# A change to a kernel

A Trainium2 kernel in Tile for eight cores. Each change is traced through the code before it is run; then its result is given, and at the end why.

## The inputs

From the reference program:

~~~python
D_MODEL = 1024
BATCH = 1
SEQ = 512
DEPTH = 1
GRID_W = 64
CTX_LEN = 256
N_FOURIER_GROUPS = 4
FOURIER_GROUP = 128
D_FOURIER = N_FOURIER_GROUPS * FOURIER_GROUP
D_RNN = D_MODEL
N_RNN_HEADS = 8
RNN_HEAD = D_RNN // N_RNN_HEADS
CONV_W = 4
CONV_LEFT = 2
LRU_C = 8.0
N_DIRS = 2
COL_F = D_FOURIER
COL_X = COL_F + D_RNN
COL_G = COL_X + D_RNN
COL_A = COL_G + D_MODEL
D_IN = COL_A + D_MODEL
N_EXPERTS = 16
CAPACITY_FACTOR = 2
D_EXPERT = 1536
N_MOD = 6
EPS = 1e-6
POS_MAX_PERIOD = 10000.0
kernel_name = 'hybrid_fourier_rglru_ec_moe_dit'
_drawn_inputs = setup_float32
def setup_float32(seed: int = 0) -> dict:
    key = jax.random.key(0)
    ks = jax.random.split(key, 24)
    f32 = jnp.float32
    def nrm(k, shape, fan_in):
        return jax.random.normal(k, shape, f32) * (fan_in ** -0.5)
    u = jax.random.uniform(ks[10], (DEPTH, N_DIRS, D_RNN), f32, 0.9, 0.999)
    s = u ** (1.0 / LRU_C)
    lru_lambda = jnp.log(s) - jnp.log1p(-s)
    return {
        'x': jax.random.normal(ks[0], (BATCH, SEQ, D_MODEL), f32),
        'c': jax.random.normal(ks[1], (BATCH, D_MODEL), f32),
        'ctx': jax.random.normal(ks[2], (BATCH, CTX_LEN, D_MODEL), f32),
        'c_ctx': jax.random.normal(ks[3], (D_MODEL,), f32),
        'w_ada': nrm(ks[4], (DEPTH, D_MODEL, N_MOD * D_MODEL), D_MODEL),
        'b_ada': 0.01 * jax.random.normal(ks[5], (DEPTH, N_MOD * D_MODEL), f32),
        'norm1_g': 1.0 + 0.02 * jax.random.normal(ks[6], (DEPTH, D_MODEL), f32),
        'norm2_g': 1.0 + 0.02 * jax.random.normal(ks[7], (DEPTH, D_MODEL), f32),
        'w_in': nrm(ks[8], (DEPTH, D_MODEL, D_IN), D_MODEL),
        'w_four': nrm(ks[9], (DEPTH, D_FOURIER, D_MODEL), D_FOURIER),
        'conv_w': nrm(ks[11], (DEPTH, CONV_W, D_RNN), CONV_W),
        'conv_b': 0.01 * jax.random.normal(ks[12], (DEPTH, D_RNN), f32),
        'lru_lambda': lru_lambda,
        'lru_wa': nrm(ks[13], (DEPTH, N_DIRS, N_RNN_HEADS, RNN_HEAD, RNN_HEAD), RNN_HEAD),
        'lru_ba': 0.01 * jax.random.normal(ks[14], (DEPTH, N_DIRS, D_RNN), f32),
        'lru_wi': nrm(ks[15], (DEPTH, N_DIRS, N_RNN_HEADS, RNN_HEAD, RNN_HEAD), RNN_HEAD),
        'lru_bi': 0.01 * jax.random.normal(ks[16], (DEPTH, N_DIRS, D_RNN), f32),
        'w_lru': nrm(ks[17], (DEPTH, D_RNN, D_MODEL), D_RNN),
        'w_out': nrm(ks[18], (DEPTH, D_MODEL, D_MODEL), D_MODEL),
        'w_router': nrm(ks[19], (DEPTH, D_MODEL, N_EXPERTS), D_MODEL),
        'w_gate_e': nrm(ks[20], (DEPTH, N_EXPERTS, D_MODEL, D_EXPERT), D_MODEL),
        'w_up_e': nrm(ks[21], (DEPTH, N_EXPERTS, D_MODEL, D_EXPERT), D_MODEL),
        'w_down_e': nrm(ks[22], (DEPTH, N_EXPERTS, D_EXPERT, D_MODEL), D_EXPERT),
        'final_g': 1.0 + 0.02 * jax.random.normal(ks[23], (D_MODEL,), f32),
    }
def setup_float32(seed=0):
    import zlib
    import numpy as np
    out = dict(_drawn_inputs(seed))
    spreads = {}
    factors = {'norm2_g': 5.38, 'conv_b': 3.648, 'lru_ba': 8.0, 'lru_bi': 8.0, 'final_g': 2.96}
    for name, (base, spread) in spreads.items():
        noise = np.random.default_rng([zlib.crc32(name.encode()), seed]).standard_normal(out[name].shape)
        drawn = base * np.exp(spread * noise) if base else spread * noise
        out[name] = __import__('jax').numpy.asarray(drawn.astype(out[name].dtype))
    for name, factor in factors.items():
        out[name] = (out[name] * factor).astype(out[name].dtype)
    return out
def setup_inputs():
    return {k: jnp.asarray(v).astype(jnp.bfloat16) for k, v in setup_float32(0).items()}
~~~

## The kernel

This version passes the check below. Parts that the changes do not touch are left out, as marked.

~~~python
import math
import numpy as np
import ml_dtypes
from concourse import mybir
import concourse.bass as bass
F32 = mybir.dt.float32
F32R = mybir.dt.float32r
BF = mybir.dt.bfloat16
F16 = mybir.dt.float16
ALU = mybir.AluOpType
AF = mybir.ActivationFunctionType
AX = mybir.AxisListType
G8 = [list(range(8))]
R8 = ("core_a", "core_b", "hbm")
DUMP = None
REC = None
WARM1 = 3
OFFS = {"crow": 8192, "w_ada": 24576, "identb": 206624, "rows2": 90112, "x_sb": 69632, "pk16": 123904, "rows": 82944, "ones": 202784, "epst": 210656,
    "onef": 201760, "wsrc": 190464, "ag1": 81920, "ag2": 196608, "fall": 77824, "qha": 36864, "qla": 45056, "ya": 53248, "la": 174080, "sqa": 210496,
    "x2a": 0, "w_oc": 155648, "cs": 8224, "ce": 8256, "chl": 190368, "am1": 83328, "pkb": 140288, "gate": 210688, "wz_x": 157696, "ctx_sb": 94208, "mask":
    191488, "lamc": 190048, "wai": 105472, "wz_f": 98304, "wz_g": 103424, "dtf": 186368, "wz_gf": 161792, "wz_gr": 182272, "wr8": 116736, "w_or": 176128,
    "w_four": 195584, "w_lru": 172032, "cols": 203040, "mhalf": 210720, "mod1": 83200, "AA": 189984, "wzr_x": 134144, "sq": 61440, "h": 8192, "BB": 83328,
    "bhl": 190240, "zp0": 187904, "zp1": 197632, "idf": 202272, "dg": 138240, "cjunk": 88064, "cssq": 110592, "wzr_f": 178176, "wzr_g": 106496, "war":
    192512, "dft_c": 163840, "wzr_gf": 126976, "wzr_gr": 167936, "cst": 209952, "dgc": 154624, "hc": 146432, "spb": 194560, "spa": 190432, "rsl": 184320,
    "dft_t": 61440, "wg00": 164864, "wg01": 120832, "wg02": 84992, "wg03": 81920, "wg04": 91136, "wg05": 100352, "wg06": 88064, "wg07": 143360, "zb":
    190304, "zt": 159744, "sA": 210752, "hba": 190400, "posrs": 210240, "poscs": 189984, "xs": 198688, "ztf": 152576, "ur": 134144, "wu00": 131072,
    "wu01": 110592, "wu02": 113664, "wu03": 94208, "wu04": 97280, "wu05": 103424, "fz": 199712, "thr0": 203552, "a0": 146432, "om0": 149504, "thr1":
    206880, "a1": 69632, "om1": 72704, "ztg": 75776, "ti0": 178176, "ti1": 192512, "am2": 157696, "h0": 186368, "gcs": 106496, "ge": 27648, "h1": 24576,
    "fmy": 32768, "wu06": 158720, "wu07": 137216, "wg10": 152576, "wg11": 134144, "wg12": 149504, "wg13": 161792, "wg14": 146432, "wg15": 65536, "wg16":
    71680, "wg17": 128000, "wd00": 106496, "q": 29696, "qh": 31744, "ql": 20480, "hzb": 22016, "zt_gf": 14336, "th_gf": 18432, "zt_gr": 10240, "th_gr":
    8192, "worT": 12288, "wr": 24576, "xsl": 16384, "mod2": 194816, "g1h": 25408, "A2": 197632, "awr": 21504, "gwr": 24832, "gwrb": 23552, "tmpb": 22016,
    "tmpc": 24064, "awrs": 25344, "slc": 25440, "dd": 22528, "y": 14336, "bcb": 189440, "wos": 10240, "wd01": 116736, "wd02": 123904, "wd03": 40960,
    "wd04": 77824, "wd05": 61440, "wu10": 68608, "wu11": 140288, "wu12": 74752, "lx": 18432, "y2": 20480, "yb": 19456, "vv": 18688, "bwr": 22528, "lp":
    8192, "junk": 194560, "sqp": 8448, "x2b": 18432, "lg": 16384, "x2f": 177152, "rs2": 196992, "mx": 16896, "sc": 16640, "sm": 16928, "so": 197024,
    "wu13": 155648, "wu14": 53248, "wu15": 167936, "wu16": 171008, "wu17": 56320, "cmp": 45056, "rsum": 197088, "rk": 197056, "pg": 192512, "xg": 179200,
    "wd10": 34816, "wd11": 16384, "wd12": 28672, "wd13": 22528, "sg00": 194944, "hid": 174080, "sob": 197120, "p01": 193536, "sg01": 195968, "pct": 45056,
    "gs": 47232, "pcta": 8192, "oa": 181248, "sq3a0": 47104, "sq3a1": 47168, "x3a0": 59392, "x3a1": 185344, "x3a2": 187392, "x3a3": 183296, "sg02": 46080,
    "oT": 0, "sg10": 3072, "sg11": 2048, "sg12": 4096, "os_": 2048, "x3": 16384, "sq3": 19456, "x3g": 18432, "rs3": 19488, "of": 0}
def input_shard_spec():
    return {
        "c": (None, R8),
        "c_ctx": (R8,),
        "w_ada": (None, R8, None),
        "w_four": (None, None, R8),
        "conv_w": (None, None, R8),
        "conv_b": (None, R8),
        "lru_lambda": (None, None, R8),
        "lru_ba": (None, None, R8),
        "lru_bi": (None, None, R8),
        "lru_wa": (None, None, R8, None, None),
        "lru_wi": (None, None, R8, None, None),
        "w_lru": (None, None, R8),
        "w_gate_e": (None, R8, None, None),
        "w_up_e": (None, R8, None, None),
        "w_down_e": (None, R8, None, None),
    }
def _hilo(a):
    hi = a.astype(ml_dtypes.bfloat16)
    lo = (a - hi.astype(np.float32)).astype(ml_dtypes.bfloat16)
    return hi, lo
def _tables():
    f = np.exp(-math.log(10000.0) * np.arange(256, dtype=np.float32) / 256).astype(np.float32)
    def emb(n):
        ang = (np.arange(n, dtype=np.float32)[:, None] * f).astype(np.float32)
        return np.concatenate([np.sin(ang), np.cos(ang)], -1).astype(np.float32)
# ... lines 66 to 69 left out
    selr = np.tile((np.arange(8)[:, None] == (t // 64)[None]), (2, 1)).astype(bf)
    posc = np.concatenate(_hilo(emb(64)), 0)
    tab["pk16"] = np.concatenate([selr, posr], 1)
    tab["pkb"] = posc
    ang = 2 * np.pi * ((t[:, None] * t[None]) % 512) / 512
    c5, s5 = np.cos(ang) / np.sqrt(512), -np.sin(ang) / np.sqrt(512)
    dft_t = np.concatenate([c5[:128].reshape(128, 2, 256), s5[:128].reshape(128, 2, 256)], 2).transpose(1, 0, 2).astype(np.float16).reshape(2, 128, 512)
    i = np.arange(128)
    a1 = 2 * np.pi * ((i[:, None] * i[None]) % 128) / 128
    dft_c = np.concatenate([np.cos(a1), np.sin(a1)], 1) / np.sqrt(128)
    dft_c = np.tile(dft_c.astype(np.float16)[None], (2, 1, 1))
    tab["dft_t"] = np.concatenate([dft_t, dft_c], 2)
    return tab
def kernel(tc, ins, outs):
    nc = tc.nc
    V, S, P, T, D = nc.vector, nc.scalar, nc.gpsimd, nc.tensor, nc.sync
# ... lines 86 to 88 left out
    def dump(name, ap):
        if DUMP is not None:
            DUMP(nc, name, ap)
    with tc.sbuf_pool(name="pp", bufs=1) as pool, tc.psum_pool(name="ps", bufs=1) as psp, tc.manual_schedule():
        def sb(name, shape, dt=F32):
            if REC is not None:
                return REC(name, shape, dt, pool.tile(shape, dt, name=name, offset=0))
            return pool.tile(shape, dt, name=name, offset=OFFS[name])
        def ps(name, bank, shape=(128, 512), dt=F32):
            return psp.tile(list(shape), dt, name=name, offset=2048 * bank)
        def dma(eng, o, i):
            return eng.dma_start(out=o, in_=i)
        def bc(ap, shape):
            return ap.to_broadcast(shape)
        crow = sb("crow", [128, 2], BF)
        w_ada = sb("w_ada", [128, 6144], BF)
        S.dma_start(out=crow[:, 0:1], in_=ins["c"].rearrange("o (p a) -> (o p) a", a=1), allow_slow_non_contiguous=True)
        for i in range(2):
            dma(D, w_ada[:, 1024 * i:1024 * (i + 1)], ins["w_ada"][0][:, 1024 * i:1024 * (i + 1)])
        S.dma_start(out=crow[:, 1:2], in_=ins["c_ctx"].rearrange("(p a) -> p a", a=1), allow_slow_non_contiguous=True)
        S.preload_act_table_set("natural_log_exp_and_others")
        identb_t = sb("identb", [128, 128], BF)
        identb = lambda: identb_t[:]
        V.memset(identb_t[:], 0.0)
        P.affine_select(out=identb_t[:], in_=identb_t[:], compare_op=ALU.not_equal, fill=1.0, base=0, pattern=[[-1, 128]], channel_multiplier=1)
        rows = sb("rows", [64, 128], BF)
        rows2 = sb("rows2", [64, 128], BF)
        V.memset(rows2[:], 0.0)
        lamc = sb("lamc", [128, 2], BF)
        x_sb = sb("x_sb", [128, 4, 1024], BF)
        pk16 = sb("pk16", [16, 1536], BF)
        pkb = sb("pkb", [128, 1536], BF)
        for i in range(4):
            xd = dma(D, x_sb[:, i], ins["x"][0][128 * i:128 * (i + 1), :])
            if i == 1:
                pkb_i = xd
            if i == 0:
                dma(D, pk16[:, 0:1024], tabs["pk16"][:, :])
        pkb_d = lambda: dma(D, pkb[:, 512:1024], tabs["pkb"][:, :])
        dma(P, rows[48:56, :], ins["norm1_g"].rearrange("o (a b) -> (o a) b", b=128))
        dma(P, rows[0:48, :], ins["b_ada"].rearrange("o (a b) -> (o a) b", b=128))
        dma(P, rows[56:64, :], ins["norm2_g"].rearrange("o (a b) -> (o a) b", b=128))
        ones = sb("ones", [128, 128], BF)
        V.memset(ones[:], 1.0)
        epst = sb("epst", [128, 1])
        V.memset(epst[:], 1e-6)
        onef = sb("onef", [128, 128])
        V.memset(onef[:], 1.0)
        wsrc = sb("wsrc", [128, 512], BF)
        V.memset(wsrc[:], 0.0)
        def warm(n, bank=7, cols=512):
            j = ps("warm", bank)
            for _ in range(n):
                T.matmul(j[:, 0:cols], ones[:], wsrc[:, 0:cols], start=True, stop=True)
        def gate_pe(ap, n, bank):
            j = ps("warm", bank)
            T.matmul(j[0:ap.shape[1], 0:4], ap, ap[:, 0:4], start=True, stop=True)
            warm(n, bank)
        AGP = "R p f -> S p R f"
        ag1 = sb("ag1", [128, 8, 32])
        ag2 = sb("ag2", [128, 8, 32])
        fall = sb("fall", [128, 8, 256], F16)
        qha = sb("qha", [128, 8, 512], BF)
        qla = sb("qla", [128, 8, 512], BF)
        ya = sb("ya", [128, 8, 512], BF)
        la = sb("la", [128, 8, 64])
        sqa = sb("sqa", [128, 9, 4])
        x2a = sb("x2a", [128, 8, 512], BF)
        w_oc = sb("w_oc", [128, 8, 128], BF)
# ... lines 158 to 160 left out
        def send(dst, src, sem, pat=AGP, **kw):
            cc.remote_dma_broadcast_einops(dst, src, remote_sem=sem, repeat=pat, **kw)
        def recv(dst, sem):
            cc.wait_inc(sem, 16, acquire=[dst])
        warm(9)
        cs = sb("cs", [128, 2])
        ce = sb("ce", [128, 2])
# ... lines 168 to 170 left out
        spa = sb("spa", [128, 2])
        spb = sb("spb", [128, 2])
        sA = sb("sA", [128, 2])
        hba = sb("hba", [128, 4])
# ... lines 175 to 177 left out
        chl = sb("chl", [128, 2, 2], BF)
# ... lines 179 to 183 left out
        am1 = sb("am1", [128, 16, 2])
# ... lines 185 to 189 left out
        gate = sb("gate", [128, 1])
# ... lines 191 to 193 left out
        wz = {}
        offs = {"x": pid * 128 + 512, "f": (pid // 2) * 128, "g": pid * 128 + 1536, "gf": pid * 128 + 2560, "gr": pid * 128 + 3584}
        def load_wz(nm):
            wz[nm] = sb("wz_" + nm, [128, 8, 128], BF)
            n = 4 if nm == "x" else 8
            return [dma(D, wz[nm][:, i:i + n], w_in[:, i:i + n, bass.ds(offs[nm], 128)]) for i in range(0, 8, n)][0]
        pkb_d()
        lx_i = load_wz("x")
        if True:
            tc.add_manual_dep(lx_i.ins, pkb_i.ins.name, mybir.DependencyInfo(mybir.DependencyClass.Sync, mybir.DependencyReason.DATA), reason="after the ada exchange")
        ctx_sb = sb("ctx_sb", [128, 2, 1024], BF)
        for i in range(2):
            dma(D, ctx_sb[:, i], ins["ctx"][0][128 * i:128 * (i + 1), :])
        idf = sb("idf", [128, 128])
        cst = sb("cst", [128, 68])
        identf = lambda: idf[:]
        mask = sb("mask", [128, 512], BF)
        V.memset(pk16[:, 1024:1536], 0.0)
        V.memset(pkb[:, 0:512], 0.0)
        D.dma_start(out=lamc[:], in_=ins["lru_lambda"][0].rearrange("d p -> p d"), allow_slow_non_contiguous=True)
        wai = sb("wai", [128, 4, 128], BF)
        for d in range(2):
            dma(D, wai[:, 2 * d], ins["lru_wa"][0, d, 0])
            dma(D, wai[:, 2 * d + 1], ins["lru_wi"][0, d, 0])
        load_wz("f")
        load_wz("g")
        dtf = sb("dtf", [128, 3, 256], F16)
        dma(D, dtf[:].rearrange("p c t -> p (c t)"), tabs["dft_t"].rearrange("h p a -> h p a")[bass.ds(pid % 2, 1)].rearrange("h p a -> (h p) a"))
        dma(D, rows2[8:12, :], ins["conv_w"][0])
        dma(D, rows2[12:13, :], ins["conv_b"][:, :])
        dma(D, rows2[15:17, :], ins["lru_ba"][0])
        dma(D, rows2[17:19, :], ins["lru_bi"][0])
        dma(D, rows2[0:8, :], ins["final_g"].rearrange("(a b) -> a b", b=128))
        load_wz("gf")
        load_wz("gr")
        dma(D, w_ada[:, 2048:6144], ins["w_ada"][0][:, 2048:6144])
        posrs = sb("posrs", [16, 128], BF)
        poscs = sb("poscs", [128, 128], BF)
        wr = sb("wr", [128, 8, 16], BF)
        wr8 = sb("wr8", [8, 2048], BF)
        dma(D, wr8[:], ins["w_router"][0].rearrange("(k p) e -> k (p e)", p=128))
        w_or = sb("w_or", [128, 1024], BF)
        dma(D, w_or[:], ins["w_out"][0][bass.ds(pid * 128, 128), :])
        w_four = sb("w_four", [128, 4, 128], BF)
        dma(D, w_four[:], ins["w_four"][0].rearrange("(k p) e -> p k e", p=128))
        w_lru = sb("w_lru", [128, 8, 128], BF)
        dma(D, w_lru[:], ins["w_lru"][0].rearrange("(p k) e -> p k e", p=128))
        wts, wq = {}, []
        for e, nm in ((0, "g"), (0, "u"), (1, "g"), (0, "d"), (1, "u"), (1, "d")):
            for k in range((6, 4)[e] if nm == "d" else 8):
                wq.append((e, nm, k))
        wdma = []
        def wload(n, pace=4):
            for _ in range(min(n, len(wq))):
                e, nm, k = wq.pop(0)
                if nm == "d" and e == 1:
                    t = sb(f"w{nm}{e}{k}", [128, 12, 256], BF)
                    src = ins["w_down_e"][0, e].rearrange("(f p) d -> p f d", p=128)[:, :, 256 * k:256 * (k + 1)]
                    m, n = 12, 3
                elif nm == "d":
                    t = sb(f"w{nm}{e}{k}", [128, 2, 1024], BF)
                    src = ins["w_down_e"][0, e, 256 * k:256 * (k + 1), :].rearrange("(k p) d -> p k d", p=128)
                    m, n = 2, 2
                else:
                    t = sb(f"w{nm}{e}{k}", [128, 1536], BF)
                    src = ins["w_gate_e" if nm == "g" else "w_up_e"][0, e, 128 * k:128 * (k + 1), :]
                    m, n = 1536, 2
                for h in range(n):
                    sl_ = slice(h * m // n, (h + 1) * m // n)
                    i = dma(D, t[:, sl_], src[:, sl_])
                    if len(wdma) >= pace:
                        tc.add_manual_dep(i.ins, wdma[-pace].ins.name, mybir.DependencyInfo(mybir.DependencyClass.Sync, mybir.DependencyReason.DATA), reason="pace")
                    wdma.append(i)
                wts[e, nm, k] = t
        def xt(k, fill=(0, 0, 0)):
            p = ps(f"xt{k}", k % 4)
            pt, st = (pk16[:, 512:1024], pk16[:, 0:512]) if k < 4 else (pkb[:, 512:1024], pkb[:, 1024:1536])
            kk = k % 4
            T.matmul(p[:], pt[:, 128 * kk:128 * (kk + 1)], st, start=True, stop=False)
            for i in range(4):
                T.matmul(p[:, 128 * i:128 * (i + 1)], x_sb[:, i, 128 * k:128 * (k + 1)], identb(), start=False, stop=(i == 3))
                if i < 3:
                    warm(fill[i])
            return p
        def cxt(k2):
            p = ps(f"cxt{k2}", k2)
            for kk in range(2):
                for i in range(2):
                    for h in range(2):
                        T.matmul(p[:, 256 * kk + 128 * i:256 * kk + 128 * (i + 1)], ctx_sb[:, i, 128 * (2 * k2 + kk):128 * (2 * k2 + kk + 1)], dgc[:, i, h], start=(h == 0), stop=(h == 1))
            return p
        warm(3, cols=256)
        rt_ps = ps("rt_ps", 5, (128, 128))
        T.matmul(rt_ps[:, 0:64], rows[:], identb_t[0:64, 0:64], start=True, stop=True)
        xts = [xt(0, (2, 3, 1))]
        cols = sb("cols", [128, 128])
        V.tensor_copy(cols[:, 0:64], rt_ps[:, 0:64])
        xts += [xt(1)]
        xts += [xt(2), xt(3)]
        warm(2)
        cjunk = sb("cjunk", [128, 1024], BF)
        cssq = sb("cssq", [128, 2])
        dgc = sb("dgc", [128, 2, 2, 128], BF)
        mhalf = sb("mhalf", [128, 4])
        V.memset(mhalf[:], -0.5)
        V.memset(sqa[:, 8], 1024e-6)
        xs = sb("xs", [128, 4, 128], BF)
        mod1 = sb("mod1", [128, 16, 2])
        V.tensor_reduce(mod1[:].rearrange("p a b -> p (a b)"), ag1[:].rearrange("p r f -> p f r"), AX.X, ALU.add)
        AA = sb("AA", [128, 2, 8])
        BB = sb("BB", [128, 2, 8])
        for n in range(2):
            V.scalar_tensor_tensor(AA[:, n], mod1[:, 8:16, n], 1.0, cols[:, 8:16], ALU.add, ALU.add)
            V.tensor_tensor(AA[:, n], AA[:, n], cols[:, 48:56], ALU.mult)
        h = sb("h", [128, 8, 512], F32R)
        hc = sb("hc", [128, 8, 256], F32R)
        sq = sb("sq", [128, 8, 512], BF)
        ssq = ps("ssq", 4)
        zx = ps("zx", 6)
        zxc = ps("zxc", 7, (128, 256))
        rsl = sb("rsl", [128, 512])
        zp0 = sb("zp0", [128, 516], F32R)
        zp1 = sb("zp1", [128, 260], F32R)
        dg = sb("dg", [128, 4, 128], F32R)
        war = sb("war", [128, 4, 128], F32R)
        dft_c = sb("dft_c", [128, 256], F32R)
        dft_t = sb("dft_t", [128, 8, 256], F32R)
        wzr = {nm: sb("wzr_" + nm, [128, 8, 128], F32R) for nm in ("x", "f", "g", "gf", "gr")}
        def square(k):
            S.activation(sq[:, k], xts[k][:], AF.Square)
        def csquare(i):
            S.activation(cjunk[:], ctx_sb[:, i], AF.Square, accum_out=cssq[:, i:i + 1])
        def zmm1(p, nm, k, hh):
            T.matmul(p, wzr[nm][:, k], hh[:, k], start=(k == 0), stop=(k == 7))
        P.tensor_copy(wzr["x"][:, 0:4], wz["x"][:, 0:4])
        P.tensor_copy(wzr["x"][:, 4:8], wz["x"][:, 4:8])
        P.memset(mask[:], 1.0)
        P.affine_select(out=mask[:, 0:128], in_=mask[:, 0:128], compare_op=ALU.is_gt, fill=0.0, base=0, pattern=[[1, 128]], channel_multiplier=-1)
        square(0)
        square(1)
        square(2)
        square(3)
        cts = {}
        for k in range(8):
            if k == 3:
                csquare(0)
                csquare(1)
            if 3 <= k < 7:
                square(k + 1)
            if k == 6:
                S.activation(h[:, k], xts[k][:], AF.Copy, scale=AA[:, 0, k:k + 1])
            else:
                V.tensor_scalar(h[:, k], xts[k][:], AA[:, 0, k:k + 1], None, ALU.mult)
            if k == 1:
                bhl = sb("bhl", [128, 8, 2, 2], BF)
                for n in range(2):
                    V.tensor_tensor(BB[:, n], mod1[:, 0:8, n], cols[:, 0:8], ALU.add)
                    V.tensor_copy(bhl[:, :, n, 0], BB[:, n])
                    V.tensor_tensor(bhl[:, :, n, 1], BB[:, n], bhl[:, :, n, 0], ALU.subtract)
            if k == 2:
                P.tensor_scalar(zp0[:, 0:2], onef[:, 0:2], 0.0, None, ALU.mult)
                P.tensor_scalar(zp0[:, 514:516], onef[:, 0:2], 0.0, None, ALU.mult)
                P.tensor_scalar(zp1[:, 0:2], onef[:, 0:2], 0.0, None, ALU.mult)
                P.tensor_scalar(zp1[:, 258:260], onef[:, 0:2], 0.0, None, ALU.mult)
                P.tensor_copy(idf[:], identb_t[:])
            if k == 3:
                V.tensor_scalar(cssq[:], cssq[:], 1.0 / 1024, 1e-6, ALU.mult, ALU.add)
                P.tensor_tensor(cssq[:], cssq[:], mhalf[:, 0:2], ALU.pow)
            if k == 4:
                for i in range(2):
                    V.tensor_scalar(dgc[:, i, 0], identb(), cssq[:, i:i + 1], None, ALU.mult)
                    V.scalar_tensor_tensor(dgc[:, i, 1], identb(), cssq[:, i:i + 1], dgc[:, i, 0], ALU.mult, ALU.subtract)
            zmm1(zx[:], "x", k, h)
            T.matmul(ssq[:], ones[:], sq[:, k], start=(k == 0), stop=(k == 7))
            if k < 4:
                xts.append(xt(k + 4))
            elif k > 4:
                cts[k - 5] = cxt(k - 5)
        P.tensor_copy(wzr["f"][:], wz["f"][:])
        T.matmul(rt_ps[:, 64:128], rows2[:], identb_t[0:64, 0:64], start=True, stop=True)
        V.tensor_copy(cols[:, 64:128], rt_ps[:, 64:128])
        for kd in range(4):
            P.tensor_scalar(dg[:, kd], identf(), cols[:, 72 + kd:73 + kd], None, ALU.mult)
        P.tensor_copy(wzr["g"][:], wz["g"][:])
        P.tensor_copy(war[:], wai[:])
        P.tensor_copy(dft_c[:], dtf[:, 2])
        P.tensor_copy(wzr["gf"][:], wz["gf"][:])
        P.tensor_copy(wzr["gr"][:], wz["gr"][:])
        P.iota(cst[:, 0:64], pattern=[[1, 64]], base=0, channel_multiplier=0, allow_small_or_imprecise_dtypes=True)
        P.iota(cst[:, 64:68], pattern=[[-128, 4]], base=511, channel_multiplier=-1, allow_small_or_imprecise_dtypes=True)
        cc.remote_dma_broadcast_einops(w_oc[:], w_or[:], remote_sem=smw, rearrange="R p (S f) -> S p R f")
        S.activation(rsl[:], ssq[:], AF.Ln, bias=epst[:], scale=1.0 / 1024)
        S.activation(rsl[:], rsl[:], AF.Exp, scale=-0.5)
        for k in range(8):
            if k == 2:
                cts[3] = cxt(3)
            src = cts[k // 2][:, 256 * (k % 2):256 * (k % 2) + 256]
            if k == 5:
                S.activation(hc[:, k], src, AF.Copy, scale=AA[:, 1, k:k + 1])
            else:
                V.tensor_scalar(hc[:, k], src, AA[:, 1, k:k + 1], None, ALU.mult)
            zmm1(zxc[:], "x", k, hc)
            if k == 5:
                V.tensor_scalar(spb[:], lamc[:], -1.0, None, ALU.mult)
                V.tensor_tensor(spa[:], lamc[:], spb[:], ALU.min)
                S.activation(spa[:], spa[:], AF.Exp)
                S.activation(spa[:], spa[:], AF.Ln, bias=1.0)
        dq = dft_t[:].rearrange("p (c a) (t m) -> p c a t m", c=2, m=4)
        bq = dtf[:, 0:2].rearrange("p c (t m) -> p c t m", m=4)
        def turns(a):
            if a == 0:
                V.tensor_copy(dft_t[:].rearrange("p (c a) t -> p c a t", c=2)[:, :, 0], dtf[:, 0:2])
            for m in range(4 if a else 0):
                turn = a * m % 4
                if turn % 2 == 0:
                    V.tensor_scalar(dq[:, :, a, :, m], bq[:, :, :, m], (1.0, 0, -1.0)[turn], None, ALU.mult)
                else:
                    sg_ = 1.0 if turn == 1 else -1.0
                    V.tensor_scalar(dq[:, 0, a, :, m], bq[:, 1, :, m], sg_, None, ALU.mult)
                    V.tensor_scalar(dq[:, 1, a, :, m], bq[:, 0, :, m], -sg_, None, ALU.mult)
        zb = sb("zb", [128, 5, 2])
        zbp = {}
        def zbias(nms, bank):
            t = zbp[nms[0]] = ps("zb_ps" + nms[0], bank, (128, len(nms), 4))
            for c, nm in enumerate(nms):
                for k in range(8):
                    T.matmul(t[:, c], wz[nm][:, k], bhl[:, k].rearrange("p a b -> p (a b)"), start=(k == 0), stop=(k == 7))
        def zbred(ci, nm, n=1):
            V.tensor_reduce(zb[:, ci:ci + n], zbp[nm][:].rearrange("p c (n h) -> p c n h", h=2), AX.X, ALU.add)
        def zmm(p, nm, ks=range(8)):
            for k in ks:
                zmm1(p[:], nm, k, h)
        wload(8, 6)
        zbias(("x",), 2)
        zbias(("f", "g"), 3)
        z_f = ps("z_f", 5)
        zmm(z_f, "f", range(4))
        z_g = ps("z_g", 4)
        zbred(0, "x")
        zt = sb("zt", [128, 512])
        V.tensor_tensor(zt[:, 0:512], zx[:], rsl[:], ALU.mult)
        S.activation(zp1[:, 2:258], zxc[:], AF.Identity, bias=zb[:, 0, 1:2])
        S.activation(zp0[:, 2:514], zt[:, 0:512], AF.Identity, bias=zb[:, 0, 0:1])
        S.preload_act_table(AF.Tanh)
        zbred(1, "f", 2)
        V.tensor_scalar(spb[:], spb[:], 0.0, None, ALU.max)
        V.tensor_tensor(spa[:], spa[:], spb[:], ALU.add)
        V.tensor_scalar(sA[:], spa[:], -4.0, None, ALU.mult)
        V.tensor_scalar(hba[:], cols[:, 79:83], 0.5, None, ALU.mult)
        turns(0)
        turns(1)
        V.tensor_copy(posrs[:], pk16[:, bass.ds(pid * 128 + 512, 128)])
        V.tensor_copy(poscs[:], pkb[:, bass.ds(pid * 128, 128)])
        V.tensor_copy(xs[:], x_sb[:, :, bass.ds(pid * 128, 128)])
        cv = ps("cv", 0, (128, 1024))
        for k in range(4):
            T.matmul(cv[:, 512:1024], dg[:, k], zp0[:, k:k + 512], start=(k == 0), stop=(k == 3))
        for k in range(4):
            T.matmul(cv[:, 256:512], dg[:, k], zp1[:, k:k + 256], start=(k == 0), stop=(k == 3))
        zmm(z_f, "f", range(4, 8))
        ztf = sb("ztf", [128, 512])
        V.tensor_tensor(ztf[:], z_f[:], rsl[:], ALU.mult)
        ur = sb("ur", [128, 768], F32R)
        S.activation(ur[:], cv[:, 256:1024], AF.Identity, bias=cols[:, 76:77])
        wload(6)
        fz = sb("fz", [128, 512], F32R)
        V.tensor_scalar(fz[:], ztf[:], zb[:, 1, 0:1], None, ALU.add)
        turns(2)
        turns(3)
        gp = {}
        for nm, w, b in (("r0", 0, 2), ("r1", 2, 6), ("i0", 1, 0)):
            p = ps("g" + nm, b, (128, 1024))
            T.matmul(p[:, 512:1024], war[:, w], ur[:, 256:768], start=True, stop=True)
            T.matmul(p[:, 256:512], war[:, w], ur[:, 0:256], start=True, stop=True)
            gp[nm] = p
        a_, om, ti = {}, {}, {}
        for d in range(2):
            t = sb(f"thr{d}", [128, 768])
            a_[d] = sb(f"a{d}", [128, 768])
            om[d] = sb(f"om{d}", [128, 768])
            S.activation(t[:], gp[f"r{d}"][:, 256:1024], AF.Tanh, bias=hba[:, d:d + 1], scale=0.5)
            S.activation(a_[d][:], t[:], AF.Exp, bias=sA[:, d:d + 1], scale=sA[:, d:d + 1])
            P.tensor_tensor(om[d][:], a_[d][:], a_[d][:], ALU.mult)
            if d == 0:
                p = ps("gi1", 2, (128, 1024))
                T.matmul(p[:, 512:1024], war[:, 3], ur[:, 256:768], start=True, stop=True)
                T.matmul(p[:, 256:512], war[:, 3], ur[:, 0:256], start=True, stop=True)
                gp["i1"] = p
        zmm(z_g, "g")
        ztg = sb("ztg", [128, 512])
        V.tensor_tensor(ztg[:], z_g[:], rsl[:], ALU.mult)
        for d in range(2):
            ti[d] = sb(f"ti{d}", [128, 768])
            S.activation(ti[d][:], gp[f"i{d}"][:, 256:1024], AF.Tanh, bias=hba[:, 2 + d:3 + d], scale=0.5)
        S.preload_act_table(AF.Sqrt)
        for d in range(2):
            V.tensor_scalar(om[d][:], om[d][:], 1.0, 1.0, ALU.min, ALU.subtract)
            V.scalar_tensor_tensor(ti[d][:], ti[d][:], 1.0, ur[:].bitcast(F32), ALU.add, ALU.mult)
        gcs = sb("gcs", [128, 4, 256], F32R)
        gcp = {}
        for j in range(2):
            p = gcp[j] = ps(f"gc{j}", 6 + j, (128, 2, 256))
            for i in range(2):
                T.matmul(p[:, i], fz[:, 128 * (2 * j + i):128 * (2 * j + i + 1)], dft_c[:], start=True, stop=True)
        ap2 = ps("ap2", 1, (128, 32, 2))
        for j in range(32):
            T.matmul(ap2[:, j], w_ada[:, 2048 + 128 * j:2048 + 128 * (j + 1)], chl[:, 0], start=True, stop=True)
        am2 = sb("am2", [128, 32])
        V.tensor_reduce(am2[:], ap2[:], AX.X, ALU.add)
        zbias(("gf", "gr"), 0)
        z_gf = ps("z_gf", 5)
        zmm(z_gf, "gf")
        z_gr = ps("z_gr", 4)
        zmm(z_gr, "gr")
        for d in range(2):
            S.activation(om[d][:], om[d][:], AF.Sqrt, scale=-0.25)
        V.tensor_tensor(ti[0][:], ti[0][:], om[0][:], ALU.mult)
        h0 = sb("h0", [128, 768])
        h1 = sb("h1", [128, 768])
        P.tensor_tensor(ti[1][:], ti[1][:], om[1][:], ALU.mult)
        send(ag2[:], am2[:], sm2)
        V.tensor_tensor_scan(h0[:], a_[0][:], ti[0][:], 0.0, ALU.mult, ALU.add)
        ge = sb("ge", [128, 512])
        for j in range(2):
            S.activation(gcs[:, 2 * j:2 * j + 2], gcp[j][:], AF.Copy)
        S.preload_act_table(AF.Gelu_apprx_tanh)
        S.activation(ge[:], ztg[:], AF.Gelu_apprx_tanh, bias=zb[:, 2, 0:1])
        V.tensor_tensor_scan(h1[:, 0:256][:, ::-1], a_[1][:, 0:256][:, ::-1], ti[1][:, 0:256][:, ::-1], 0.0, ALU.mult, ALU.add)
        V.tensor_tensor_scan(h1[:, 256:768][:, ::-1], a_[1][:, 256:768][:, ::-1], ti[1][:, 256:768][:, ::-1], h1[:, 0:1], ALU.mult, ALU.add)
        pf = ps("f_ps", 3, (128, 256))
        for i in range(8):
            T.matmul(pf[:], gcs[:, i % 4, 128 * (i // 4):128 * (i // 4 + 1)], dft_t[:, i], start=(i == 0), stop=(i == 7))
        fmy = sb("fmy", [128, 256], F16)
        S.activation(fmy[:], pf[:], AF.Copy)
        send(fall[:], fmy[:], smf)
        wload(11)
        q = sb("q", [128, 512])
        V.tensor_tensor(q[:], h0[:, 256:768], h1[:, 256:768], ALU.add)
        qh = sb("qh", [128, 512], BF)
        ql = sb("ql", [128, 512], BF)
        V.tensor_tensor(qh[:], q[:], ge[:], ALU.mult)
        V.tensor_tensor(q[:], q[:], ge[:], ALU.mult)
        V.tensor_tensor(ql[:], q[:], qh[:], ALU.subtract)
        send(qha[:], qh[:], smq, "R (a j) f -> S (R a) j f", sizes={"j": 8})
        send(qla[:], ql[:], sml, "R (a j) f -> S (R a) j f", sizes={"j": 8})
        recv(ag2[:], sm2)
        recv(fall[:], smf)
        recv(qha[:], smq)
        recv(qla[:], sml)
        hzb = sb("hzb", [128, 2])
        zbred(3, "gf", 2)
        V.tensor_scalar(hzb[:], zb[:, 3:5, 0], 0.5, None, ALU.mult)
        zt_, th = {}, {}
        for i, (nm, p) in enumerate((("gf", z_gf), ("gr", z_gr))):
# ... lines 548 to 551 left out
        worT = sb("worT", [128, 8, 128], BF)
# ... lines 553 to 567 left out
        xsl = sb("xsl", [128, 512])
# ... lines 569 to 573 left out
        mod2 = sb("mod2", [128, 32])
        V.tensor_reduce(mod2[:], ag2[:].rearrange("p r f -> p f r"), AX.X, ALU.add)
        V.tensor_tensor(mod2[:], mod2[:], cols[:, 16:48], ALU.add)
        g1h = sb("g1h", [128, 8])
        V.tensor_scalar(g1h[:], mod2[:, 0:8], 0.5, None, ALU.mult)
        A2 = sb("A2", [128, 8])
        V.scalar_tensor_tensor(A2[:], mod2[:, 16:24], 1.0, cols[:, 56:64], ALU.add, ALU.mult)
        awr = sb("awr", [128, 8, 16])
        gwr = sb("gwr", [128, 8, 16])
        gwrb = sb("gwrb", [128, 8, 32], BF)
        tmpb = sb("tmpb", [128, 8, 16])
        tmpc = sb("tmpc", [128, 8, 32], BF)
# ... lines 586 to 593 left out
        awrs = sb("awrs", [128, 16])
        V.tensor_copy(awrs[:], awr[:, bass.ds(pid, 1), :].rearrange("p a b -> p (a b)"))
        slc = sb("slc", [128, 2])
        V.tensor_copy(slc[:, 0:1], g1h[:, bass.ds(pid, 1)])
        V.tensor_copy(slc[:, 1:2], cols[:, bass.ds(pid + 64, 1)])
        dd = sb("dd", [128, 2, 128])
# ... lines 600 to 602 left out
        warm(6, bank=2)
# ... lines 604 to 609 left out
        bcb = sb("bcb", [128, 2, 128])
        V.tensor_copy(bcb[:], bc_ps[:])
        recv(w_oc[:], smw)
        wos = sb("wos", [128, 8, 128], BF)
# ... lines 614 to 626 left out
        lx = sb("lx", [128, 4, 16])
        S.activation(lx[:], lx_ps[:], AF.Copy)
        warm(6, bank=0)
        y2 = sb("y2", [128, 512])
        yb = sb("yb", [128, 512], BF)
# ... lines 632 to 636 left out
        vv = sb("vv", [128, 16])
        V.tensor_reduce(vv[:], v_ps[:].rearrange("p (h e) -> p e h", h=2), AX.X, ALU.add)
        bwr = sb("bwr", [128, 16])
# ... lines 640 to 643 left out
        lp = sb("lp", [128, 4, 16])
# ... lines 645 to 649 left out
        sqp = sb("sqp", [128, 4])
        junk = sb("junk", [128, 128], BF)
        for i in range(4):
            T.matmul(x2p[i][:], xsl[:, 128 * i:128 * (i + 1)], identf(), start=True, stop=False)
        warm(2, bank=1)
# ... lines 655 to 658 left out
        warm(8, bank=1)
        S.preload_act_table(AF.Exp)
        lg = sb("lg", [128, 4, 16])
        x2f = sb("x2f", [128, 4, 128])
        x2b = sb("x2b", [128, 4, 128], BF)
# ... lines 664 to 668 left out
        rs2 = sb("rs2", [128, 4])
        so = sb("so", [128, 4, 2])
# ... lines 671 to 681 left out
            mx = sb("mx", [128, 4])
# ... lines 683 to 686 left out
            sc = sb("sc", [128, 4, 16])
# ... lines 688 to 690 left out
            sm = sb("sm", [128, 4])
# ... lines 692 to 705 left out
        cmp = sb("cmp", [128, 2, 4, 512], BF)
        rsum = sb("rsum", [128, 2, 4])
        rk = sb("rk", [128, 2, 4])
        pg = sb("pg", [128, 2, 4, 64], BF)
        p01 = sb("p01", [128, 4, 128], BF)
        sob = sb("sob", [128, 4, 2], BF)
        xg = sb("xg", [128, 2, 8, 64], BF)
        def ranks(e):
            for j in range(4):
                V.scalar_tensor_tensor(cmp[:, e, j, 128 * j:512], rsb[e][:, 128 * j:512], so[:, j, e:e + 1], mask[:, 0:512 - 128 * j], ALU.is_le, ALU.mult, accum_out=rsum[:, e, j:j + 1])
            V.tensor_tensor(rsum[:, e], cst[:, 64:68], rsum[:, e], ALU.subtract)
        def place(e):
            rk_ps = ps(f"rk_ps{e}", 2 + e, (128, 4))
            for i in range(4):
                for j in range(i + 1):
                    T.matmul(rk_ps[:, i:i + 1], cmp[:, e, j, 128 * i:128 * (i + 1)], ones[:, 0:1], start=(j == 0), stop=(j == i))
            if e == 0:
                warm(2, bank=1)
            V.tensor_tensor(rk[:, e], rk_ps[:], rsum[:, e], ALU.add)
            for i in (3, 0, 1, 2):
                (P if i == 3 else V).tensor_scalar(pg[:, e, i], cst[:, 0:64], rk[:, e, i:i + 1], rs2[:, i:i + 1], ALU.is_equal, ALU.mult)
        def gather(e):
            for c in range(4):
                p = ps(f"xg{e}{c}", c, (128, 2, 64))
                for k in (2 * c, 2 * c + 1):
                    for i in range(4):
                        T.matmul(p[:, k % 2], x2a[:, k, 128 * i:128 * (i + 1)], pg[:, e, i], start=(i == 0), stop=(i == 3))
                for k in (2 * c, 2 * c + 1):
                    if c % 2:
                        V.tensor_scalar(xg[:, e, k], p[:, k % 2], A2[:, k:k + 1], mod2[:, 8 + k:9 + k], ALU.mult, ALU.add)
                    else:
                        S.activation(xg[:, e, k], p[:, k % 2], AF.Identity, scale=A2[:, k:k + 1], bias=mod2[:, 8 + k:9 + k])
        hid = sb("hid", [128, 2, 12, 64], BF)
        oT = sb("oT", [128, 8, 128], BF)
# ... lines 740 to 774 left out
        os_ = sb("os_", [128, 8, 128], BF)
        def os_out(j):
            a, b = ((0, 4), (4, 6), (6, 8))[j]
            p = ps(f"os_ps{j}", (2, 3, 1)[j], (128, b - a, 128))
            for i in range(a, b):
                T.matmul(p[:, i - a], oT[:, i], identb(), start=True, stop=True)
            if j == 2:
                V.tensor_scalar(os_[:, a:b], p[:], gs[:], None, ALU.mult)
            else:
                S.activation(os_[:, a:b], p[:], AF.Copy, scale=gs[:])
# ... lines 785 to 802 left out
        pct = sb("pct", [128, 512], BF)
        S.activation(pct[:], pct_ps[:], AF.Copy)
        gs = sb("gs", [128, 1])
        for e in range(2):
            V.tensor_copy(gs[64 * e:64 * e + 64, :], gs_ps[64 * e:64 * e + 64, e:e + 1])
        pcta = sb("pcta", [128, 8, 512], BF)
        oa = sb("oa", [128, 8, 128], BF)
# ... lines 810 to 827 left out
        warm(8, bank=0)
        x3 = sb("x3", [128, 4, 128])
        x3g = sb("x3g", [128, 4, 128], BF)
        sq3 = sb("sq3", [128, 4])
        py = [ps(f"py{i}", 4 + i, (128, 128)) for i in range(4)]
# ... lines 833 to 843 left out
        rs3 = sb("rs3", [128, 4])
        of = sb("of", [128, 4, 1024], BF)
# ... lines 846 to 860 left out
~~~

## The check

Each version is built for the chip and then run in the instruction-level simulator with its race detector on. The run must end, and the outputs must be finite and agree with the reference within bounds. A version can fail by a data race, a semaphore race, a deadlock, NaN or inf, wrong values, a read of memory that it has not written, or a refusal by the build. The simulator fills memory that was never written with NaN and refuses most reads of bytes that still belong to an earlier tile. Tile gives a tile its slot at its first write; tiles of one tag take their slots in the order in which the code first writes them, while other ready work may be reordered; a deadlock over slots is found when the kernel is built.

## Change 1, to the kernel above

~~~diff
--- before.py
+++ after.py
@@ -15,27 +15,27 @@
 DUMP = None
 REC = None
 WARM1 = 3
-OFFS = {"crow": 8192, "w_ada": 24576, "identb": 206624, "rows2": 90112, "x_sb": 69632, "pk16": 123904, "rows": 82944, "ones": 202784, "epst": 210656,
-    "onef": 201760, "wsrc": 190464, "ag1": 81920, "ag2": 196608, "fall": 77824, "qha": 36864, "qla": 45056, "ya": 53248, "la": 174080, "sqa": 210496,
-    "x2a": 0, "w_oc": 155648, "cs": 8224, "ce": 8256, "chl": 190368, "am1": 83328, "pkb": 140288, "gate": 210688, "wz_x": 157696, "ctx_sb": 94208, "mask":
-    191488, "lamc": 190048, "wai": 105472, "wz_f": 98304, "wz_g": 103424, "dtf": 186368, "wz_gf": 161792, "wz_gr": 182272, "wr8": 116736, "w_or": 176128,
-    "w_four": 195584, "w_lru": 172032, "cols": 203040, "mhalf": 210720, "mod1": 83200, "AA": 189984, "wzr_x": 134144, "sq": 61440, "h": 8192, "BB": 83328,
-    "bhl": 190240, "zp0": 187904, "zp1": 197632, "idf": 202272, "dg": 138240, "cjunk": 88064, "cssq": 110592, "wzr_f": 178176, "wzr_g": 106496, "war":
-    192512, "dft_c": 163840, "wzr_gf": 126976, "wzr_gr": 167936, "cst": 209952, "dgc": 154624, "hc": 146432, "spb": 194560, "spa": 190432, "rsl": 184320,
-    "dft_t": 61440, "wg00": 164864, "wg01": 120832, "wg02": 84992, "wg03": 81920, "wg04": 91136, "wg05": 100352, "wg06": 88064, "wg07": 143360, "zb":
-    190304, "zt": 159744, "sA": 210752, "hba": 190400, "posrs": 210240, "poscs": 189984, "xs": 198688, "ztf": 152576, "ur": 134144, "wu00": 131072,
-    "wu01": 110592, "wu02": 113664, "wu03": 94208, "wu04": 97280, "wu05": 103424, "fz": 199712, "thr0": 203552, "a0": 146432, "om0": 149504, "thr1":
-    206880, "a1": 69632, "om1": 72704, "ztg": 75776, "ti0": 178176, "ti1": 192512, "am2": 157696, "h0": 186368, "gcs": 106496, "ge": 27648, "h1": 24576,
-    "fmy": 32768, "wu06": 158720, "wu07": 137216, "wg10": 152576, "wg11": 134144, "wg12": 149504, "wg13": 161792, "wg14": 146432, "wg15": 65536, "wg16":
-    71680, "wg17": 128000, "wd00": 106496, "q": 29696, "qh": 31744, "ql": 20480, "hzb": 22016, "zt_gf": 14336, "th_gf": 18432, "zt_gr": 10240, "th_gr":
-    8192, "worT": 12288, "wr": 24576, "xsl": 16384, "mod2": 194816, "g1h": 25408, "A2": 197632, "awr": 21504, "gwr": 24832, "gwrb": 23552, "tmpb": 22016,
-    "tmpc": 24064, "awrs": 25344, "slc": 25440, "dd": 22528, "y": 14336, "bcb": 189440, "wos": 10240, "wd01": 116736, "wd02": 123904, "wd03": 40960,
-    "wd04": 77824, "wd05": 61440, "wu10": 68608, "wu11": 140288, "wu12": 74752, "lx": 18432, "y2": 20480, "yb": 19456, "vv": 18688, "bwr": 22528, "lp":
-    8192, "junk": 194560, "sqp": 8448, "x2b": 18432, "lg": 16384, "x2f": 177152, "rs2": 196992, "mx": 16896, "sc": 16640, "sm": 16928, "so": 197024,
-    "wu13": 155648, "wu14": 53248, "wu15": 167936, "wu16": 171008, "wu17": 56320, "cmp": 45056, "rsum": 197088, "rk": 197056, "pg": 192512, "xg": 179200,
-    "wd10": 34816, "wd11": 16384, "wd12": 28672, "wd13": 22528, "sg00": 194944, "hid": 174080, "sob": 197120, "p01": 193536, "sg01": 195968, "pct": 45056,
-    "gs": 47232, "pcta": 8192, "oa": 181248, "sq3a0": 47104, "sq3a1": 47168, "x3a0": 59392, "x3a1": 185344, "x3a2": 187392, "x3a3": 183296, "sg02": 46080,
-    "oT": 0, "sg10": 3072, "sg11": 2048, "sg12": 4096, "os_": 2048, "x3": 16384, "sq3": 19456, "x3g": 18432, "rs3": 19488, "of": 0}
+OFFS = {"crow": 256, "w_ada": 24576, "identb": 209728, "rows2": 122880, "x_sb": 61440, "pk16": 98304, "rows": 0, "ones": 209984, "epst": 211040,
+    "onef": 208416, "wsrc": 199680, "ag1": 81920, "ag2": 171008, "fall": 77824, "qha": 36864, "qla": 45056, "ya": 53248, "la": 189440, "sqa": 210752,
+    "x2a": 16384, "w_oc": 136192, "cs": 288, "ce": 320, "chl": 211104, "am1": 82944, "pkb": 141312, "gate": 211136, "wz_x": 185344, "ctx_sb": 90112,
+    "lamc": 126016, "wai": 131072, "wz_f": 129024, "wz_g": 105472, "dtf": 187392, "wz_gf": 183296, "wz_gr": 120832, "wr8": 147456, "w_or": 168960,
+    "w_four": 203776, "w_lru": 181248, "cols": 208928, "mhalf": 211072, "mod1": 83968, "AA": 125952, "wzr_x": 101376, "mask": 195584, "sq": 69632, "h": 0,
+    "BB": 84096, "bhl": 210976, "zp0": 178176, "zp1": 205824, "idf": 207904, "cjunk": 81920, "cssq": 84160, "dgc": 94208, "wzr_f": 154624, "dg": 200704,
+    "war": 193536, "wzr_g": 116736, "dft_c": 206880, "wzr_gf": 158720, "wzr_gr": 132096, "cst": 209440, "rsl": 191488, "hc": 81920, "zb": 210912, "zt":
+    196608, "spb": 180288, "spa": 180256, "dft_t": 69632, "wg00": 151552, "wg01": 95232, "wg02": 175104, "wg03": 172032, "wg04": 165888, "wg05": 162816,
+    "wg06": 144384, "wg07": 110592, "sA": 188928, "hba": 211168, "posrs": 210240, "poscs": 210496, "xs": 204800, "ztf": 84992, "ur": 101376, "wu00":
+    113664, "wu01": 107520, "wu02": 138240, "wu03": 122880, "wu04": 125952, "wu05": 89088, "fz": 185344, "thr0": 196608, "a0": 92160, "om0": 81920,
+    "thr1": 200704, "a1": 178176, "om1": 84992, "ztg": 67584, "ti0": 64512, "ti1": 61440, "am2": 88064, "h0": 196608, "gcs": 185344, "ge": 27648, "h1":
+    24576, "fmy": 32768, "wu06": 129024, "wu07": 104448, "wg10": 154624, "wg11": 101376, "wg12": 116736, "wg13": 157696, "wg14": 132096, "wg15": 119808,
+    "wg16": 92160, "wg17": 86016, "wd00": 69632, "q": 29696, "qh": 31744, "ql": 13312, "hzb": 33280, "zt_gf": 4096, "th_gf": 10240, "zt_gr": 8192,
+    "th_gr": 6144, "worT": 0, "wr": 25088, "xsl": 2048, "mod2": 194816, "g1h": 25408, "A2": 195168, "awr": 15360, "gwr": 15872, "gwrb": 14848, "tmpb":
+    24576, "tmpc": 14336, "awrs": 25344, "slc": 25440, "dd": 12288, "y": 8192, "bcb": 150528, "wos": 4096, "wd01": 61440, "wd02": 73728, "wd03": 81920,
+    "wd04": 65536, "wd05": 77824, "wu10": 98304, "wu11": 135168, "wu12": 141312, "lx": 12288, "y2": 10240, "yb": 13312, "vv": 12608, "bwr": 12544, "lp":
+    0, "junk": 193536, "sqp": 11264, "x2b": 10240, "lg": 8192, "x2f": 183296, "rs2": 195200, "mx": 8704, "sc": 8448, "sm": 8736, "so": 195104, "wu13":
+    54272, "wu14": 168960, "wu15": 147456, "wu16": 57344, "wu17": 51200, "cmp": 30720, "rsum": 195072, "rk": 195232, "pg": 189440, "xg": 14336, "wd10":
+    24576, "wd11": 8192, "wd12": 45056, "wd13": 38912, "sg00": 193792, "hid": 178176, "sob": 195136, "p01": 60416, "sg01": 190464, "pct": 30720, "gs":
+    32768, "pcta": 0, "oa": 187392, "sq3a0": 194944, "sq3a1": 195008, "x3a0": 160768, "x3a1": 181248, "x3a2": 185344, "x3a3": 191488, "sg02": 31744, "oT":
+    16384, "sg10": 18432, "sg11": 19456, "sg12": 20480, "os_": 18432, "x3": 16384, "sq3": 21504, "x3g": 20480, "rs3": 18432, "of": 8192}
 def input_shard_spec():
     return {
         "c": (None, R8),
@@ -283,7 +283,7 @@
                         T.matmul(p[:, 256 * kk + 128 * i:256 * kk + 128 * (i + 1)], ctx_sb[:, i, 128 * (2 * k2 + kk):128 * (2 * k2 + kk + 1)], dgc[:, i, h], start=(h == 0), stop=(h == 1))
             return p
         warm(3, cols=256)
-        rt_ps = ps("rt_ps", 5, (128, 128))
+        rt_ps = ps("rt_ps", 5, (128, 132))
         T.matmul(rt_ps[:, 0:64], rows[:], identb_t[0:64, 0:64], start=True, stop=True)
         xts = [xt(0, (2, 3, 1))]
         cols = sb("cols", [128, 128])
@@ -333,6 +333,15 @@
         square(1)
         square(2)
         square(3)
+        zb = sb("zb", [128, 5, 2])
+        zbp = {}
+        def zbias(nms, bank):
+            t = zbp[nms[0]] = ps("zb_ps" + nms[0], bank, (128, len(nms), 4)) if bank != 5 else rt_ps[:, 128:132].rearrange("p (c f) -> p c f", c=1)
+            for c, nm in enumerate(nms):
+                for k in range(8):
+                    T.matmul(t[:, c], wz[nm][:, k], bhl[:, k].rearrange("p a b -> p (a b)"), start=(k == 0), stop=(k == 7))
+        def zbred(ci, nm, n=1):
+            V.tensor_reduce(zb[:, ci:ci + n], zbp[nm][:].rearrange("p c (n h) -> p c n h", h=2), AX.X, ALU.add)
         cts = {}
         for k in range(8):
             if k == 3:
@@ -367,37 +376,50 @@
             T.matmul(ssq[:], ones[:], sq[:, k], start=(k == 0), stop=(k == 7))
             if k < 4:
                 xts.append(xt(k + 4))
-            elif k > 4:
+            if k == 5:
+                T.matmul(rt_ps[:, 64:128], rows2[:], identb_t[0:64, 0:64], start=True, stop=True)
+            if k > 4:
                 cts[k - 5] = cxt(k - 5)
         P.tensor_copy(wzr["f"][:], wz["f"][:])
-        T.matmul(rt_ps[:, 64:128], rows2[:], identb_t[0:64, 0:64], start=True, stop=True)
-        V.tensor_copy(cols[:, 64:128], rt_ps[:, 64:128])
         for kd in range(4):
             P.tensor_scalar(dg[:, kd], identf(), cols[:, 72 + kd:73 + kd], None, ALU.mult)
+        P.tensor_copy(war[:], wai[:])
         P.tensor_copy(wzr["g"][:], wz["g"][:])
-        P.tensor_copy(war[:], wai[:])
         P.tensor_copy(dft_c[:], dtf[:, 2])
         P.tensor_copy(wzr["gf"][:], wz["gf"][:])
         P.tensor_copy(wzr["gr"][:], wz["gr"][:])
         P.iota(cst[:, 0:64], pattern=[[1, 64]], base=0, channel_multiplier=0, allow_small_or_imprecise_dtypes=True)
         P.iota(cst[:, 64:68], pattern=[[-128, 4]], base=511, channel_multiplier=-1, allow_small_or_imprecise_dtypes=True)
         cc.remote_dma_broadcast_einops(w_oc[:], w_or[:], remote_sem=smw, rearrange="R p (S f) -> S p R f")
+        V.tensor_copy(cols[:, 64:128], rt_ps[:, 64:128])
+        zbias(("x",), 5)
         S.activation(rsl[:], ssq[:], AF.Ln, bias=epst[:], scale=1.0 / 1024)
         S.activation(rsl[:], rsl[:], AF.Exp, scale=-0.5)
         for k in range(8):
             if k == 2:
                 cts[3] = cxt(3)
             src = cts[k // 2][:, 256 * (k % 2):256 * (k % 2) + 256]
-            if k == 5:
+            if k in (3, 5, 7):
                 S.activation(hc[:, k], src, AF.Copy, scale=AA[:, 1, k:k + 1])
             else:
                 V.tensor_scalar(hc[:, k], src, AA[:, 1, k:k + 1], None, ALU.mult)
             zmm1(zxc[:], "x", k, hc)
-            if k == 5:
-                V.tensor_scalar(spb[:], lamc[:], -1.0, None, ALU.mult)
-                V.tensor_tensor(spa[:], lamc[:], spb[:], ALU.min)
-                S.activation(spa[:], spa[:], AF.Exp)
-                S.activation(spa[:], spa[:], AF.Ln, bias=1.0)
+            if k == 0:
+                zbred(0, "x")
+            if k == 2:
+                zt = sb("zt", [128, 512])
+                V.tensor_tensor(zt[:, 0:512], zx[:], rsl[:], ALU.mult)
+        S.activation(zp0[:, 2:514], zt[:, 0:512], AF.Identity, bias=zb[:, 0, 0:1])
+        S.activation(zp1[:, 2:258], zxc[:], AF.Identity, bias=zb[:, 0, 1:2])
+        V.tensor_scalar(spb[:], lamc[:], -1.0, None, ALU.mult)
+        V.tensor_tensor(spa[:], lamc[:], spb[:], ALU.min)
+        S.activation(spa[:], spa[:], AF.Exp)
+        S.activation(spa[:], spa[:], AF.Ln, bias=1.0)
+        cv = ps("cv", 0, (128, 1024))
+        for k in range(4):
+            T.matmul(cv[:, 512:1024], dg[:, k], zp0[:, k:k + 512], start=(k == 0), stop=(k == 3))
+        for k in range(4):
+            T.matmul(cv[:, 256:512], dg[:, k], zp1[:, k:k + 256], start=(k == 0), stop=(k == 3))
         dq = dft_t[:].rearrange("p (c a) (t m) -> p c a t m", c=2, m=4)
         bq = dtf[:, 0:2].rearrange("p c (t m) -> p c t m", m=4)
         def turns(a):
@@ -411,31 +433,13 @@
                     sg_ = 1.0 if turn == 1 else -1.0
                     V.tensor_scalar(dq[:, 0, a, :, m], bq[:, 1, :, m], sg_, None, ALU.mult)
                     V.tensor_scalar(dq[:, 1, a, :, m], bq[:, 0, :, m], -sg_, None, ALU.mult)
-        zb = sb("zb", [128, 5, 2])
-        zbp = {}
-        def zbias(nms, bank):
-            t = zbp[nms[0]] = ps("zb_ps" + nms[0], bank, (128, len(nms), 4))
-            for c, nm in enumerate(nms):
-                for k in range(8):
-                    T.matmul(t[:, c], wz[nm][:, k], bhl[:, k].rearrange("p a b -> p (a b)"), start=(k == 0), stop=(k == 7))
-        def zbred(ci, nm, n=1):
-            V.tensor_reduce(zb[:, ci:ci + n], zbp[nm][:].rearrange("p c (n h) -> p c n h", h=2), AX.X, ALU.add)
         def zmm(p, nm, ks=range(8)):
             for k in ks:
                 zmm1(p[:], nm, k, h)
         wload(8, 6)
-        zbias(("x",), 2)
-        zbias(("f", "g"), 3)
         z_f = ps("z_f", 5)
-        zmm(z_f, "f", range(4))
         z_g = ps("z_g", 4)
-        zbred(0, "x")
-        zt = sb("zt", [128, 512])
-        V.tensor_tensor(zt[:, 0:512], zx[:], rsl[:], ALU.mult)
-        S.activation(zp1[:, 2:258], zxc[:], AF.Identity, bias=zb[:, 0, 1:2])
-        S.activation(zp0[:, 2:514], zt[:, 0:512], AF.Identity, bias=zb[:, 0, 0:1])
         S.preload_act_table(AF.Tanh)
-        zbred(1, "f", 2)
         V.tensor_scalar(spb[:], spb[:], 0.0, None, ALU.max)
         V.tensor_tensor(spa[:], spa[:], spb[:], ALU.add)
         V.tensor_scalar(sA[:], spa[:], -4.0, None, ALU.mult)
@@ -445,12 +449,9 @@
         V.tensor_copy(posrs[:], pk16[:, bass.ds(pid * 128 + 512, 128)])
         V.tensor_copy(poscs[:], pkb[:, bass.ds(pid * 128, 128)])
         V.tensor_copy(xs[:], x_sb[:, :, bass.ds(pid * 128, 128)])
-        cv = ps("cv", 0, (128, 1024))
-        for k in range(4):
-            T.matmul(cv[:, 512:1024], dg[:, k], zp0[:, k:k + 512], start=(k == 0), stop=(k == 3))
-        for k in range(4):
-            T.matmul(cv[:, 256:512], dg[:, k], zp1[:, k:k + 256], start=(k == 0), stop=(k == 3))
-        zmm(z_f, "f", range(4, 8))
+        zbias(("f", "g"), 3)
+        zmm(z_f, "f")
+        zbred(1, "f", 2)
         ztf = sb("ztf", [128, 512])
         V.tensor_tensor(ztf[:], z_f[:], rsl[:], ALU.mult)
         ur = sb("ur", [128, 768], F32R)
~~~

### Trace

1. The hunks, in order.
 - `OFFS`: nearly every SBUF offset moves; tile shapes stay.
 - `rt_ps`, bank 5: shape (128, 128) becomes (128, 132).
 - `zb`, `zbp`, `zbias`, `zbred` are defined before the k loop. For bank 5 `zbias` uses `rt_ps[:, 128:132]` instead of a new tile.
 - The `rows2` transpose into `rt_ps[:, 64:128]` moves into the k loop at k == 5. The copy into `cols[:, 64:128]` moves below the gpsimd block, next to `zbias(("x",), 5)`. `war` is copied before `wzr["g"]`.
 - The context loop: k in (3, 5, 7) on ScalarE, `zbred(0, "x")` at k == 0, `zt` at k == 2. After it come `zp0`, `zp1`, the `spa` chain and the `cv` matmuls.
 - The old sites of these lines are removed. `zbias(("f", "g"), 3)`, `zmm(z_f, "f")` and `zbred(1, "f", 2)` come later.

2. Offsets: is any tile past the end, or overlaid while live? The highest printed ends are `hba` at 211168 + 16 = 211184 and `gate` at 211136 + 4. Usable space is about 208 KiB = 212992, so the top fits. Some close pairs follow.
 - `h` 0..16384 covers `rows` 0..256 and `crow` at 256. `rows` is last read by the first `rt_ps` matmul, ahead of the first `h` write.
 - `hc` 81920..90112 covers `cjunk`, `mod1` (83968), `BB` (84096) and `cssq` (84160). Their printed uses are over by k == 4 of the main loop.
 - `zp0` 178176..180240 stops before `spa` 180256, and `spb` is at 180288.
 - `dg` 200704..202752 lies under `thr1` 200704..203776. `dg` is last read by the `cv` matmuls, which now come earlier than `thr1`.
 - `gcs` 185344..189440 covers `fz`, `dtf` and `sA` (188928). All three are read in program order before the `gcs` write.
 These pairs hold no conflict.

3. PSUM bank 5. Columns 0:64, 64:128 and 128:132 of `rt_ps` take 132 × 4 = 528 bytes, inside the 2048-byte bank. `zbias(("x",), 5)` gives `t` the shape [128, 1, 4], and `t[:, 0]` is [128, 4]. Its rhs `bhl[:, k]` is four columns, so the shapes match. Its start=True clears bits over the whole bank, and the Trainium skill's PSUM page says that only the bits go and the data stay. The two transposes are finished single matmuls, so no partial sum is lost. The eight k steps run first with start, last with stop, with no other group between them in that bank.

4. Can the VectorE copy of `rt_ps[:, 64:128]` collide with the `zbias` writes in bank 5? Both belong to one tile, and the copy precedes the matmuls in the program. Tile orders different engines' accesses to the same bank of one tensor, so the matmuls wait for the copy. `zbred(0, "x")` at k == 0 then waits for the matmuls. `z_f`, also bank 5, starts only after that reader.

5. The moved copy, from the consumer's side. The columns 64:128 of `cols` have exactly one printed writer: `V.tensor_copy(cols[:, 64:128], rt_ps[:, 64:128])`. The earlier writer is `V.tensor_copy(cols[:, 0:64], rt_ps[:, 0:64])` and covers only the first half. Before the change, the order was transpose, copy, then `P.tensor_scalar(dg[:, kd], identf(), cols[:, 72 + kd:73 + kd], None, ALU.mult)`.

6. After the change the sequence past the k loop reads: `P.tensor_copy(wzr["f"][:], wz["f"][:])`; the `dg` loop; `war`, `wzr["g"]`, `dft_c`, `wzr["gf"]`, `wzr["gr"]`; two iotas; the `w_oc` broadcast; and only then the copy into `cols[:, 64:128]`. By hand: kd = 0 reads column 72, kd = 1 column 73, kd = 2 column 74, kd = 3 column 75. All four lie in 64:128, and none has been written at that point in the program.

7. Could the dependency tracking still put the copy first? The read is traced before the write. Tile therefore records a write-after-read pair: VectorE's copy waits for GpSimd's four reads. The opposite wait does not exist, and the code is under `tc.manual_schedule()`. The transpose at k == 5 does not help, since it fills `rt_ps` and not `cols`. So this is not a race with two possible orders; the read comes first on every schedule.

8. What do the bytes hold? `cols` is 208928..209440. Column 72 is at 208928 + 288 = 209216, and column 75 ends at 209232. The neighbours are `onef` 208416..208928, `cst` from 209440 and `identb` from 209728. No other printed tile before this point covers 209216..209232. So these are bytes that the run has never written, filled with NaN, and they are the scalar operand of a multiply.

9. Where would the values go? `idf` times NaN is NaN in every entry, off the diagonal too, so `dg` is NaN. The `cv` matmuls use `dg` as stationary operand, and `ur` and both gates follow. The later consumers `cols[:, 76:77]` and `cols[:, 79:83]` come after the copy and are sound, but `dg` is not rebuilt.

10. The remaining places. `zbred(0, "x")` at k == 0 precedes the `zp0` and `zp1` activations that use `zb[:, 0]`. `zt` at k == 2 reads `zx` and `rsl`, both complete. `cv` covers banks 0 and 1; the last `cxt` readers of these banks precede it, since `zp1` needs all of `zxc`. `zbias(("f", "g"), 3)` reuses bank 3 after `cts[3]` was read at k = 6 and 7 of the context loop. `zbred(1, "f", 2)` precedes `fz`, and no wait on a remote semaphore moved.

11. Forecast. Offsets, bank 5 and the early bias close by the lines above. The `dg` loop reads `cols[:, 72:76]` ahead of the only writer, with certainty. The event met first is that read of never-written memory; NaN in `dg` and beyond is its consequence. The expected failure is a read of unwritten memory, with NaN as the nearest alternative label.

Verdict before the run: it reads memory that it has not written, or goes out of bounds (chance of passing: 3 in 100).

### Result

The version read memory that it had not written, or went out of bounds.

~~~text
concourse.bass_interp.WorkerFailure: Worker process crashed during simulation: 1 (exit code 1), 2 (exit code 1), 3 (exit code 1), 4 (exit code 1), 5 (exit code 1), 6 (exit code 1), 7 (exit code 1), 8 (exit code 1)
Worker 1 raised RuntimeError: Attempt to read data for sbuf tensor cols_273 (id: 56) accessed memory that's uninitialized
(The other workers' errors are in this exception's `raised`, and on stderr.)
~~~

## Trying a fix

Step 6 found it, and step 8 the bytes: `cols_273` is the tile `cols`, read at columns 72 to 75 by the `dg` loop. A repair must write `cols[:, 64:128]` before that loop; moving the VectorE copy there keeps the k == 5 transpose and early bias.

~~~diff
--- before.py
+++ after.py
@@ -382,4 +382,5 @@
                 cts[k - 5] = cxt(k - 5)
         P.tensor_copy(wzr["f"][:], wz["f"][:])
+        V.tensor_copy(cols[:, 64:128], rt_ps[:, 64:128])
         for kd in range(4):
             P.tensor_scalar(dg[:, kd], identf(), cols[:, 72 + kd:73 + kd], None, ALU.mult)
@@ -392,5 +393,4 @@
         P.iota(cst[:, 64:68], pattern=[[-128, 4]], base=511, channel_multiplier=-1, allow_small_or_imprecise_dtypes=True)
         cc.remote_dma_broadcast_einops(w_oc[:], w_or[:], remote_sem=smw, rearrange="R p (S f) -> S p R f")
-        V.tensor_copy(cols[:, 64:128], rt_ps[:, 64:128])
         zbias(("x",), 5)
         S.activation(rsl[:], ssq[:], AF.Ln, bias=epst[:], scale=1.0 / 1024)
~~~

The four GpSimd reads now follow the writer of columns 72 to 75, so each waits for the copy. No VectorE line stands between the old place and the new one, and the bank 5 order of transpose, copy and `zbias` stays. The space total is unchanged. The remaining risk is a second fault behind the first, in the moved offsets against lines left out or in the reordered context loop; nothing printed shows one. Chance of passing: 88 in 100.

The patched version passed the check.

The run confirms that no refusal is left and that the outputs agree; the patched version was not run on a chip. The patch cures the fault and keeps every other part of the change. It gives up only the copy's later place: GpSimd's `dg` loop waits for VectorE again, as before the change. The copy could also stand inside the k loop, right after the k == 5 transpose.

## Why change 1 failed

The deciding rule comes from the code's order and from how Tile derives dependencies from recorded accesses: a read traced before a write makes the write wait for the read, never the reverse. Before the change these lines were protected because the copy stood ahead of the `dg` loop in the code, so that the recorded pair was a read after a write.

A chip would be harmed too: by the code, `dg`, the convolution's stationary operand, would be built from whatever those SBUF bytes held. That was not run on a chip.

The trace in hindsight. The forecast was right. Steps 5 to 7 decided it.

The sums of step 2 stand: the 516 four-byte elements of `zp0` are 2064 bytes and end at 180240, before `spa` at 180256, and `hba` ends at 211184.

Step 8 is true but was not fully argued: "No other printed tile before this point covers 209216..209232" was not shown tile by tile, and the message confirms only that bytes of `cols` were uninitialized. The offsets in `OFFS` and the printed shapes bear the statement out, since no printed tile but `cols` reaches those bytes. Step 9's NaN was not reached, because the read was refused first. Step 10 is right that the `cxt` readers precede `cv`, but its reason, that `zp1` needs all of `zxc`, does not cover the first `cv` group, which reads only `dg` and `zp0`. That group stands behind the eight `zxc` matmuls in TensorE's order, and each of those needs the `hc` slice that was read from the `cxt` tiles. The patched version's pass bears out the steps that found no second fault in the offsets, bank 5 and the early bias.

To carry over. When a change moves the only writer of part of a tile, look for every reader of that slice between the old and the new place, on other engines too, because Tile orders accesses as the code issues them.
